# A change to a kernel

A Trainium2 kernel in raw Bass. Each change is traced through the code before it is run; then its result is given, and at the end why.

## The inputs

From the reference program:

~~~python
D_MODEL = 1024
BATCH = 1
SEQ = 256
DEPTH = 2
N_NSA_HEADS = 8
N_NSA_KV = 2
NSA_GROUP = N_NSA_HEADS // N_NSA_KV
N_SB_HEADS = 4
N_FOX_HEADS = 4
HEAD_DIM = D_MODEL // (N_NSA_HEADS + N_SB_HEADS + N_FOX_HEADS)
MIX_WIDTH = (N_NSA_HEADS + N_SB_HEADS + N_FOX_HEADS) * HEAD_DIM
ROPE_DIM = HEAD_DIM // 4
ROPE_THETA = 500000.0
CMP_BLOCK = 32
CMP_STRIDE = 16
CMP_HIDDEN = HEAD_DIM
SEL_BLOCK = 64
SEL_TOPK = 16
WINDOW = 512
Q_BLOCK = 128
SEL_Q_BLOCK = 32
MEM_LEN = 256
N_MEM_HEADS = 4
MEM_HEAD_DIM = 64
D_FF = 2816
CONV_WIDTH = 3
EPS = 1e-6
NSA_Q = N_NSA_HEADS * HEAD_DIM
NSA_KV = N_NSA_KV * HEAD_DIM
NSA_GATES = 3 * N_NSA_HEADS
SB_W = N_SB_HEADS * HEAD_DIM
FOX_W = N_FOX_HEADS * HEAD_DIM
IN_COLS = NSA_Q + 6 * NSA_KV + NSA_GATES + 3 * SB_W + 3 * FOX_W + N_FOX_HEADS
GRID_W = 64
CTX_LEN = 256
N_MIXERS = 2
RET_HEADS = 4
RET_QK_DIM = D_MODEL // RET_HEADS
RET_V_DIM = 2 * D_MODEL // RET_HEADS
RET_CHUNK = 128
DECAY_EXP_FWD = 5.0
DECAY_EXP_BWD = 5.5
def setup_inputs(seed=0):
    out = dict(first_inputs(seed))
    for name, value in second_inputs(seed + 1).items():
        if name != "x":
            out[name + "_2"] = value
    return out
def setup_inputs(seed=0):
    import zlib
    import numpy as np
    out = dict(_drawn_inputs(seed))
    spreads = {}
    factors = {'norm_mix': 3.144,
     'b_forget': 3.522,
     'cmp_pe_k': 8.0,
     'norm_cross': 8.0,
     'norm_mem': 8.0,
     'conv_b': 4.748,
     'norm_mix_2': 3.9,
     'norm_ffn_2': 6.535,
     'final_norm_2': 2.715}
    for name, (base, spread) in spreads.items():
        noise = np.random.default_rng([zlib.crc32(name.encode()), seed]).standard_normal(out[name].shape)
        drawn = base * np.exp(spread * noise) if base else spread * noise
        out[name] = __import__('jax').numpy.asarray(drawn.astype(out[name].dtype))
    for name, factor in factors.items():
        out[name] = (out[name] * factor).astype(out[name].dtype)
    return out
~~~

## The kernel

This version passes the check below. Parts that the changes do not touch are left out, as marked.

~~~python
import numpy as np
from contextlib import ExitStack
import concourse.bass as bass
from concourse import mybir
S = 256
D = 1024
KB = D // 128
DEPTH = 2
DH = 64
D_FF = 2816
FB = D_FF // 128
NC_BLK = 16
N_CMP = 15
CMP_L = 32
# ... lines 15 to 17 left out
PIECE = 1024
RING = 8
# ... lines 20 to 33 left out
def stage_table():
    table, r, p, j = [], 0, 0, 0
    for name, i, n, ada in STAGES:
        steps = n // 2
# ... lines 38 to 45 left out
TABLE, N_STREAM = stage_table()
# ... lines 47 to 58 left out
V_MIX = _take(2 * KB)
# ... lines 60 to 65 left out
V_PE = _take(DEPTH * 2 * CMP_L)
# ... lines 67 to 72 left out
NV = _v[0]
# ... lines 74 to 137 left out
        self.eng, self.sem, self.n, self.i, self.per = eng, sem, 0, None, 0
# ... lines 139 to 149 left out
def transformer(nc, xT_d, memT_d, ctxT_d, cond_d, stream_d, vecs_d, const_d, rope1_d, rope2_d, decay_d,
# ... lines 151 to 154 left out
    with ctx:
        def sb(name, shape, dt=F32):
            return ctx.enter_context(nc.sbuf_tensor(name, shape, dt))
        def sem(name):
            return ctx.enter_context(nc.semaphore(name))
# ... lines 160 to 162 left out
        WX = sb("WX", [128, PIECE], F32R)
# ... lines 164 to 166 left out
        AH, AL = AHs[:, :, :, 0:S], ALs[:, :, :, 0:S]
# ... lines 168 to 173 left out
        vecs = sb("vecs", [128, NV])
# ... lines 175 to 179 left out
        gw = sb("gw", [128, KB, 32])
        gwg = sb("gwg", [128, KB, 32])
# ... lines 182 to 197 left out
        cvs = sb("cv", [128, 2, S + 2])
        cv = cvs[:, :, 0:S]
# ... lines 200 to 208 left out
        def at(name, shape, kb, dt=F32):
            return nc.alloc_sbuf_tensor_at(name, shape, dt, offset=arena_at + kb * 1024)
        P = at("P", [128, 22, S], 0)
# ... lines 212 to 215 left out
        rows_k = at("rows_k", [128, CMP_L, 2 * NC_BLK], 44)
        PT = at("PT", [128, 2, 2, 512], 28)
        rope1 = at("rope1", [128, 2, S], 56)
        VCb = at("VCb", [128, 4, 128], 58)
        mq = at("mq", [128, 2, S], 60)
        sT = mq
# ... lines 222 to 228 stand in the diff
        FH = at("FH", [128, FB, S], 0, F32R)
        FL = at("FL", [128, FB, S], 22, F32R)
        Q2 = at("Q2", [128, 8, S], 0)
        G2 = at("G2", [128, 16, S], 8)
        K2 = at("K2", [128, 8, 2 * S], 24)
        W2 = at("W2", [128, RET_HEADS, 4, S], 24)
# ... lines 235 to 238 left out
        rope2 = at("rope2", [128, 4 * S], 56)
# ... lines 240 to 244 left out
        accs = ctx.enter_context(nc.psum_tensor("accs", [128, 4, 512], F32))
        projs = ctx.enter_context(nc.psum_tensor("projs", [128, 2, 512], F32))
        acc = [accs[:, i, :] for i in range(4)]
        proj = [projs[:, i, :] for i in range(2)]
        ob = [ctx.enter_context(nc.psum_tensor(f"ob{i}", [128, 512], F32)) for i in range(2)]
        misc = ob[1]
# ... lines 251 to 256 stand in the diff
            sem(n) for n in ("in_rope1", "in_rope2", "in_gw", "in_w1v", "in_w1k", "in_w2"))
        in_decay = [sem("in_decay0"), sem("in_decay1")]
        arrived = [sem(f"arrived{r}") for r in range(RING)]
        loaded = sem("loaded")
        consumed = sem("consumed")
        wh_ready = sem("wh_ready")
        mm_done = sem("mm_done")
        bank_free = [sem("bank_free0"), sem("bank_free1")]
        sq_ready, sq_used, rms_ready = sem("sq_ready"), sem("sq_used"), sem("rms_ready")
        t_ready, nh_ready, nl_ready = sem("t_ready"), sem("nh_ready"), sem("nl_ready")
        x_ready = sem("x_ready")
        a_chain, v_chain, p_chain = sem("a_chain"), sem("v_chain"), sem("p_chain")
# ... lines 269 to 275 stand in the diff
            sem(n) for n in ("kb_ready", "part_mm", "part_ready", "hid_mm", "hid_ready", "cmp_mm", "kc_ready", "vc_ready", "zero_ready"))
        st_mm, st_ready, cs_mm, cs_ready, ce_ready, pc_ready, pct_mm, pct_ready = (
            sem(n) for n in ("st_mm", "st_ready", "cs_mm", "cs_ready", "ce_ready", "pc_ready", "pct_mm", "pct_ready"))
        sc_ready, max_ready, exp_ready, p_ready, t_mm, pt_ready, pv_done = (
            sem(n) for n in ("sc_ready", "max_ready", "exp_ready", "p_ready", "t_mm", "pt_ready", "pv_done"))
        ln_ready, sp_ready, cut_ready = (sem(n) for n in ("ln_ready", "sp_ready", "cut_ready"))
        oh_ready, ol_ready = sem("oh_ready"), sem("ol_ready")
        tap_ready, silu_ready, prod_ready, fh_ready, fl2_ready = (
            sem(n) for n in ("tap_ready", "silu_ready", "prod_ready", "fh_ready", "fl2_ready"))
        in_cond, mod_ready, ret_sc, ret_w, ret_o, ret_g, ret_sq, ret_ms, ret_rms, ret_t, ret_h, ret_l = (
            sem(n) for n in ("in_cond", "mod_ready", "ret_sc", "ret_w", "ret_o", "ret_g", "ret_sq", "ret_ms", "ret_rms", "ret_t", "ret_h", "ret_l"))
        y_ready, out_done, ret_v = sem("y_ready"), sem("out_done"), sem("ret_v")
        both_ready = sem("both_ready")
        sum_ready, ms_done, gl_ready, gate_sum, conv_ready = (
            sem(n) for n in ("sum_ready", "ms_done", "gl_ready", "gate_sum", "conv_ready"))
        bank_done = sem("bank_done")
        still_ready = sem("still_ready")
# ... lines 293 to 301 left out
        def finish(units):
            for n, u in enumerate(units):
                u["ends"] = n + 1 == len(units) or units[n + 1]["b"] != u["b"]
                u["starts"] = n == 0 or units[n - 1]["b"] != u["b"]
            return units
        def count(units, kind):
            return sum(u["kind"] == kind for u in units)
        def tiles(un):
# ... lines 310 to 315 stand in the diff
            return mod[:, 48 * layer + KB * c:48 * layer + KB * c + KB]
        def is_first(step):
            return type(step) is int and step == 0
        def loop(eng, steps, step, chain=None, per=0, peel=0):
            for i in range(peel):
                step(i, False)
            if steps > 1:
# ... lines 323 to 326 left out
                if chain:
                    chain.leave(steps - 1)
            step(steps - 1, True)
        @block.sync
# ... lines 331 to 342 stand in the diff
                if r >= LAG:
                    sp.wait_ge(arrived[r - LAG], 16)
                    sp.sem_inc(loaded, 1)
            sp.dma_start(rope1[:], rope1_d).then_inc(in_rope1, 16)
            def ask(r, turn, s):
                sp.wait_ge(consumed, r - (RING - 1))
                sp.dma_start(ring[:, s, :], stream_d[r]).then_inc(arrived[s], 16)
                back = (s - LAG) % RING
                sp.wait_ge(arrived[back], turn * 16 + (16 if back < s else 0))
                sp.sem_inc(loaded, 1)
            full = N_STREAM // RING
# ... lines 354 to 358 left out
            for r in range(N_STREAM - LAG, N_STREAM):
                sp.wait_ge(arrived[r % RING], 16 * (r // RING + 1))
                sp.sem_inc(loaded, 1)
            for kb in range(KB):
                sp.wait_ge(y_ready, kb + 1)
                sp.dma_start(out_d[:, kb, :], ybuf[:, kb, :]).then_inc(out_done, 16)
            sp.wait_ge(out_done, 16 * KB)
        @block.scalar
        def _(act):
# ... lines 368 to 370 left out
            def split(r, s):
                act.wait_ge(loaded, r + 1)
                A(WH[:, s, :], ring[:, r % RING, :], ACT.Copy).then_inc(wh_ready, 1)
# ... lines 374 to 376 left out
            def split_both(r):
                act.wait_ge(loaded, r + 1)
                A(WH[:, 0, :], ring[:, r % RING, :], ACT.Copy).then_inc(wh_ready, 2)
            def weights(k, evac=None, per=0, peel=0, before=None, tail=None, after=None, evac_first=False, banks=True, late=None, raw=None):
                st = TABLE[k]
                def step(i, last):
                    if last and raw:
                        split_ahead(TABLE[k + 1]["r0"] + 1)
                        act.wait_ge(mm_done, i * 2 + (st["p0"] + 1))
                        split_both(TABLE[k + 1]["r0"])
                        raw()
                        return
                    if late and is_first(i):
                        late()
                    if late and is_first(i) and not last:
                        for s in range(2):
                            act.wait_ge(mm_done, st["p0"] + s + 1)
                            split(next_piece(st, i, s), s)
                        if evac:
                            evac(0, 0)
                        return
                    for s in range(2):
                        if last and s == 1 and tail:
                            tail()
                        act.wait_ge(mm_done, i * 2 + (st["p0"] + s + 1))
                        if before:
                            before(i, s)
                        if evac and evac_first:
                            evac(i, s)
                        if not last:
                            split(next_piece(st, i, s), s)
                        elif k + 1 < len(TABLE):
                            split(TABLE[k + 1]["r0"] + s, s)
                        if late and evac and s == 0 and type(i) is int and i == 1:
                            evac(0, 1)
                            continue
                        if late and evac and s == 1 and type(i) is int and i == 1:
                            evac(1, 0)
                        if evac and not evac_first:
                            evac(i, s)
# ... lines 417 to 424 left out
            def upper(step, count):
                act.wait_ge(prod_ready, count)
                A(FH[:, step, :], prod[:], ACT.Copy).then_inc(fh_ready, 1)
# ... lines 428 to 496 left out
            def attend(units):
                u0, U = n["u"], len(units)
                def exps(v):
                    u, un = u0 + v, units[v]
                    prob, score = prob_of(u), scores_of(u)
                    if un["kind"] == "stick":
# ... lines 503 to 507 left out
                        A(prob[:, :, 0:384], prob[:, :, 0:384], ACT.Ln, bias=1.0).then_inc(ln_ready, 1)
# ... lines 509 to 516 left out
                    ins.then_inc(exp_ready, 1)
                    n["soft"] += 1
                def turned_copy(v):
                    u, un = u0 + v, units[v]
                    act.wait_ge(t_mm, u + 1)
                    if u >= 2:
                        act.wait_ge(pv_done, u - 1)
                    w = 512 if un["kind"] == "full" else 384
# ... lines 525 to 531 stand in the diff
                    n["o"] += 1
                exps(0)
                for v in range(U):
# ... lines 535 to 537 left out
                    if v and units[v - 1]["ends"]:
                        out_block(v - 1)
                out_block(U - 1)
                n["u"] += U
            act.preload_act_table(ACT.Sqrt)
            for i in range(DEPTH):
# ... lines 544 to 551 stand in the diff
                    for kb in range(4, KB):
                        raw_high(gain, kb, 0)
                    split(0, 0)
                    act.wait_ge(loaded, 2)
                    A(WX[:], ring[:, 1, :], ACT.Copy).then_inc(wh_ready, 1)
                    act.wait_ge(in_ones, 16)
                    raw_squares()
                def memory_kv(step, s):
                    A((mq if step == 0 else mk)[:, s, :], proj[s][:, 0:S], ACT.Copy).then_inc(bank_free[s], 1)
                def turned_out(t, dst, bank):
                    act.wait_ge(turn_mm, 4 * i + t + 1)
                    A(dst, bank.rearrange("p (a n) -> p a n", a=4), ACT.Copy).then_inc(turned, 1)
                def memory_high(*blocks):
                    for kb in blocks:
                        high(n["scaled"], kb, sel=1)
# ... lines 567 to 579 stand in the diff
                    if step == 2:
                        swap(1, 1, 9, 2)
# ... lines 582 to 585 left out
                    if step == 0:
                        act.wait_ge(mm_done, TABLE[k0]["p0"])
                        act.dma_start(gw[:], gw_d[i]).then_inc(in_gw, 16)
# ... lines 589 to 595 left out
                    if step == 3 and i == 0:
                        root()
                        act.dma_start(crow[:], cond_d[0:1, :].to_broadcast([128, PIECE])).then_inc(in_cond, 16)
                        act.dma_start(crow_ctx[:], cond_d[1:2, :].to_broadcast([128, PIECE])).then_inc(in_cond, 16)
# ... lines 600 to 604 left out
                    if step == 5:
# ... lines 606 to 608 left out
                        A(csum[:], accs[:, 0:2, 0:DH], ACT.Copy).then_inc(part_ready, 1)
                        memory_high(0, 1)
                    if step == 6:
# ... lines 612 to 616 left out
                        A(hidk[:], acc[2][0:64, 2 * NC_BLK:4 * NC_BLK].rearrange("p (g n) -> p g n", g=2), ACT.Silu).then_inc(hid_ready, 1)
# ... lines 618 to 666 left out
                def up(step, s):
# ... lines 668 to 681 left out
                    if s == 1:
                        act.wait_ge(conv_ready, step * 2 + (n["conv"] + 1))
                        A(cv[:, 0, :], cv[:, 0, :], ACT.Silu).then_inc(silu_ready, 1)
# ... lines 685 to 694 left out
            def second_ffn(k, layer):
                def swiglu(step, s):
                    if s == 0:
                        if is_first(step):
                            act.preload_act_table(ACT.Silu)
                        act.wait_ge(bank_free[0], step + (n["q"] + 2))
                        A(cv[:, 0, :], cv[:, 0, :], ACT.Silu, bias=cvs[:, 0, S:S + 1]).then_inc(silu_ready, 1)
# ... lines 702 to 710 left out
            def gained_square(kb):
                act.wait_ge(sq_used, 8 * n["norm"] + kb + 5)
                A(scr1[:, kb % 4, :], x[:, kb, :], ACT.Square, scale=vecs[:, V_FINAL1 + kb:V_FINAL1 + kb + 1]).then_inc(sq_ready, 1)
# ... lines 714 to 728 left out
            n["x"] += 8
            def swap(rot, steps):
# ... lines 731 to 739 stand in the diff
                if step in (0, 1):
                    act.wait_ge(in_ctx, 16)
# ... lines 742 to 749 left out
            def gate(i, s):
                A(G2[:, i * 2 + s, :], proj[s][:, 0:S], ACT.Silu).then_inc(bank_free[s], 1)
# ... lines 752 to 755 left out
            def keys(i, s):
                A(K2[:, i * 2 + s, :], proj[s][:], ACT.Copy, scale=256 ** -0.5).then_inc(bank_free[s], 1)
# ... lines 758 to 762 left out
            def ret_root(h):
                act.wait_ge(ret_ms, h + 1)
                A(rms[:], proj[0][:, 0:S], ACT.Sqrt, bias=eps, scale=1.0 / 512).then_inc(ret_rms, 1)
            def ret_high(h):
                act.wait_ge(ret_t, h + 1)
                A(GH[:, 4 * h:4 * h + 4, :], G2[:, 4 * h:4 * h + 4, :], ACT.Copy).then_inc(ret_h, 1)
            def values(i, s):
                h, part = divmod(2 * i + s, 4)
                if part == 3:
                    for t in range(2):
                        A(V2[:, h % 2, t, :], acc[t], ACT.Copy).then_inc(ret_v, 1)
            def heads(i, s):
                h, part = divmod(2 * i + s, 4)
# ... lines 776 to 810 left out
        def _(dve):
# ... lines 812 to 845 left out
            def weights(k, evac=None, per=0, peel=False, before=None, gate=None, into_x=False, after=None, raw=None, ahead=None, late=None):
                st = TABLE[k]
                def part(i, last):
                    def ada(a):
# ... lines 850 to 950 left out
            def low(m, kb, sel=0, shift=None):
                dve.wait_ge(nh_ready, 8 * m + kb + 1)
                hi = AH[:, kb, sel, :].bitcast(F32)
# ... lines 954 to 973 left out
            def attend(units):
# ... lines 975 to 983 left out
                def second(v):
                    u, un = u0 + v, units[v]
                    prob = prob_of(u)
# ... lines 987 to 992 left out
                    dve.wait_ge(exp_ready, n["soft"] + 1)
# ... lines 994 to 1024 left out
            dve.wait_ge(setup_v, 3)
            dve.sem_inc(bank_free[0], 1)
            dve.sem_inc(bank_free[1], 1)
# ... lines 1028 to 1034 stand in the diff
                    split(0, 0, 0)
# ... lines 1036 to 1043 stand in the diff
                    dve.wait_ge(cos_done, 4 * i + part + 1)
                    V.tensor_tensor(P[:, b0:b0 + nb, :], P[:, b0:b0 + nb, :], cv[:, 0:nb, :], ALU.add).then_inc(rope_done, 1)
                    dve.wait_ge(rope_done, 4 * i + part + 1)
                def memory_scaled(*blocks):
                    for kb in blocks:
                        scaled(n["split"], memT, gain_m, kb, rstd_m)
                def memory_low(*blocks):
# ... lines 1051 to 1080 stand in the diff
                        V.scalar_tensor_tensor(out=fa[:], in0=fu[:], scalar=-1.0, in1=fu[:], op0=ALU.mult, op1=ALU.max).then_inc(fa_ready, 1)
                        memory_low(0, 1)
                        memory_scaled(4, 5)
# ... lines 1084 to 1098 left out
                    if step == 9:
# ... lines 1100 to 1106 left out
                        V.tensor_tensor(cs[:], cs[:], cmx[:].unsqueeze(3).to_broadcast([128, 2, 8, NC_BLK]), ALU.subtract).then_inc(cs_ready, 1)
                    if step == 10:
# ... lines 1109 to 1113 left out
                        V.tensor_tensor(cs[:], cs[:], cmx[:].unsqueeze(3).to_broadcast([128, 2, 8, NC_BLK]), ALU.mult).then_inc(pc_ready, 1)
                def mixed(step, s):
# ... lines 1116 to 1121 left out
                    ins.then_inc(bank_free[s], 1)
# ... lines 1123 to 1191 left out
            def second_ffn(k, layer):
                def product(step, s):
                    V.tensor_tensor(cvs[:, s, :], bank(step, s)[:, 0:S + 2], rstd1[:], ALU.mult).then_inc(bank_free[s], 1)
                    if s == 1:
                        dve.wait_ge(bank_free[1], step + (n["q"] + 2))
# ... lines 1197 to 1207 left out
                if layer == 0:
                    weights(k + 1, gate=mod_of(layer, 5), into_x=True, raw=(gs[:, 2, :], 0, mod_of(1, 0)), ahead=lambda: modulations(1))
# ... lines 1210 to 1217 stand in the diff
                dve.wait_ge(cos_done, 4 * DEPTH + rot + 1)
                V.tensor_tensor(what[:, 2 * h:2 * h + 2, 0:S], what[:, 2 * h:2 * h + 2, 0:S], cv[:], ALU.add).then_inc(rope_done, 1)
                dve.wait_ge(rope_done, 4 * DEPTH + rot + 1)
            def context(step):
                if step == 0:
                    dve.wait_ge(in_rope2, 16)
                    for kb in range(KB):
                        V.scalar_tensor_tensor(out=x[:, kb, :], in0=x[:, kb, :], scalar=vecs[:, V_FINAL1 + kb:V_FINAL1 + kb + 1], in1=rstd[:],
# ... lines 1226 to 1234 stand in the diff
                if step in (6, 8):
                    for kb in range(2 * step - 12, 2 * step - 8):
# ... lines 1237 to 1240 left out
            weights(K, after=context)
            weights(K + 1, after=lambda step: context(4 + step))
# ... lines 1243 to 1251 stand in the diff
                dve.wait_ge(ret_sc, h + 1)
                dve.wait_ge(in_decay[h % 2], 16 * (h // 2 + 1))
                for b in range(2):
                    V.tensor_tensor(W2[:, h, 2 * b:2 * b + 2, :].rearrange("p a n -> p (a n)"), proj[b],
# ... lines 1256 to 1262 left out
            def normed(h):
# ... lines 1264 to 1266 left out
                V.tensor_tensor(g4, g4, rstd[:].unsqueeze(1).to_broadcast([128, 4, S]), ALU.mult).then_inc(ret_t, 1)
# ... lines 1268 to 1271 left out
            def values(i, s):
                h, part = divmod(2 * i + s, 4)
                if part == 3:
                    for t in range(2, 4):
                        V.tensor_copy(V2[:, h % 2, t, :], acc[t]).then_inc(ret_v, 1)
            def heads(i, s):
# ... lines 1278 to 1286 stand in the diff
                if part == 3:
                    if h + 1 < RET_HEADS:
                        decayed(h + 1)
                    gated(h)
                if part == 0 and h:
                    normed(h - 1)
# ... lines 1293 to 1302 left out
            def conv_in(i, s):
                V.tensor_tensor(cvs[:, s, :], bank(i, s)[:, 0:S + 2], rstd1[:], ALU.mult).then_inc(bank_free[s], 1)
                if s == 1:
                    dve.wait_ge(bank_free[1], i + (n["q"] + 2))
# ... lines 1307 to 1323 left out
            def conv_gate(i, s):
                V.tensor_tensor(cvs[:, s, :], proj[s][:, 0:S + 2], rstd1[:], ALU.mult).then_inc(bank_free[s], 1)
                dve.wait_ge(bank_free[s], i + (n["q"] + 2))
# ... lines 1327 to 1336 left out
            norm(x, vecs[:, V_FINAL:V_FINAL + KB], final=(ybuf, y_ready))
        @block.gpsimd
        def _(pool):
            G = nc.gpsimd
            G.memset(still[:], 0.0).then_inc(still_ready, 1)
# ... lines 1342 to 1348 stand in the diff
            q = 0
            for i in range(DEPTH):
                def compressed_rows(which, blk, out):
                    pe0 = V_PE + (2 * i + which) * CMP_L
                    for g in range(2):
                        own = slice(64 * g, 64 * g + 64)
                        src = P[own, blk, :].rearrange("p (n r) -> p r n", r=16)
                        for half in range(2):
                            ins = G.tensor_tensor(out[own, 16 * half:16 * half + 16, NC_BLK * g:NC_BLK * g + N_CMP], src[:, :, half:half + N_CMP],
                                                  vecs[own, pe0 + 16 * half:pe0 + 16 * half + 16].unsqueeze(2).to_broadcast([64, 16, N_CMP]),
                                                  ALU.add)
# ... lines 1360 to 1369 stand in the diff
                cosine(0, 8, 1)
                cosine(1, 9, 2)
                pool.wait_ge(cos_done, 4 * i + 2)
                pool.wait_ge(rope_done, 4 * i + 1)
# ... lines 1374 to 1386 left out
                with pool.Fori(0, FB) as step:
                    pool.wait_ge(fh_ready, step + (n["fh"] + 1))
                    G.tensor_tensor(FL[:, bass.ds(step, 1), :].squeeze(1), prod[:], FH[:, bass.ds(step, 1), :].squeeze(1).bitcast(F32),
                                    ALU.subtract).then_inc(fl2_ready, 1)
                n["fh"] += FB
            pool.wait_ge(in_rope2, 16)
# ... lines 1393 to 1399 stand in the diff
            pool.wait_ge(mm_done, TABLE[DEPTH * len(FIRST) + 6]["p0"])
            G.memset(CU[:, :, 0:1], 0.0).then_inc(p_chain, 1)
            G.memset(CU[:, :, S + 1:S + 2], 0.0).then_inc(p_chain, 1)
# ... lines 1403 to 1405 left out
        def _(pe):
            T = nc.tensor
            n = dict(norm=0, split=0, raw=0, q=0, u=0, soft=0, o=0, bank=0)
            def mm(out, lhsT, rhs, start, stop):
                return T.matmul(out, lhsT, rhs, start=start, stop=stop, skip_group_check=True)
            def turn_over(count, bank=ob[0]):
                for _ in range(count):
                    mm(bank[:], still[:, 0:128], still[:], True, True)
            def upper(s, t):
                return WH[:, s, 128 * t:128 * t + 128]
# ... lines 1416 to 1430 left out
            def make(k, hi, lo, w=S, fresh=False, after=None, raw=False):
                st = TABLE[k]
# ... lines 1433 to 1443 stand in the diff
                        pe.wait_ge(consumed, piece_place(st, i, s) + 1)
                        for kb in range(KB):
                            ins = mm(banks[s][:, 0:w], lower(s, kb), hi(kb), False, kb == KB - 1)
                        ins.then_inc(mm_done, 1)
                def first_step():
                    pe.wait_ge(wh_ready, st["p0"] + 2)
                    for s in range(2):
                        pe.wait_ge(bank_free[s], q)
                    for kb in range(KB):
                        pe.wait_ge(nh_ready, normed + kb + 1)
                        for s in range(2):
                            mm(proj[s][:, 0:w], upper(s, kb), hi(kb), kb == 0, False)
                        pe.wait_ge(nl_ready, normed + kb + 1)
                        for s in range(2):
                            mm(proj[s][:, 0:w], upper(s, kb), lo(kb), False, False)
                    for s in range(2):
                        pe.wait_ge(consumed, piece_place(st, 0, s) + 1)
                        for kb in range(KB):
                            ins = mm(proj[s][:, 0:w], lower(s, kb), hi(kb), False, kb == KB - 1)
                        ins.then_inc(mm_done, 1)
# ... lines 1464 to 1475 stand in the diff
                            mm(proj[s][:, 0:w], upper(0, kb) if s == 0 else WX[:, 128 * kb:128 * kb + 128], lo(kb), False, False)
                    summed(0)
                    summed(1)
                    for s in range(2):
                        pe.wait_ge(consumed, piece_place(st, 0, s) + 1)
                        for kb in range(KB):
                            if s == 0 and kb == 5:
                                pe.wait_ge(sum_ready, n["raw"] + 1)
                                mm(misc[:, S:2 * S], ones, rms[:], True, True).then_inc(ms_done, 1)
                            ins = mm(proj[s][:, 0:w], lower(s, kb), hi(kb), False, kb == KB - 1)
# ... lines 1486 to 1492 stand in the diff
                    first_step()
                elif alone:
                    step(0)
# ... lines 1496 to 1508 stand in the diff
                n["q"] += st["steps"]
            def add(k, hi, lo, after_first=None, until=None):
                st = TABLE[k]
                def half(t):
                    return acc[t // 2][:, t % 2 * S:t % 2 * S + S]
                def step(i, first):
                    for s in range(2):
                        pe.wait_ge(wh_ready, i * 2 + (st["p0"] + s + 1))
                        for t in range(8):
                            mm(half(t), upper(s, t), hi(i, s), first and s == 0 and t % 2 == 0, False)
                            mm(half(t), upper(s, t), lo(i, s), False, False)
                        pe.wait_ge(consumed, piece_place(st, i, s) + 1)
                        for t in range(8):
                            ins = mm(half(t), lower(s, t), hi(i, s), False, False)
                        ins.then_inc(mm_done, 1)
                def last_step(i, first):
                    for s in range(2):
                        pe.wait_ge(wh_ready, i * 2 + (st["p0"] + s + 1))
# ... lines 1527 to 1562 left out
            def attend(units, before=None, fill=0):
                u0, U = n["u"], len(units)
                softs = [n["soft"] + sum(w["kind"] != "stick" for w in units[:v + 1]) for v in range(U)]
                both = (0, 64)
                def scores(v):
                    u, un = u0 + v, units[v]
                    score = scores_of(u)
                    if v >= 2:
                        pe.wait_ge(exp_ready, softs[v - 2])
# ... lines 1572 to 1595 left out
                def turn(v):
                    u, un = u0 + v, units[v]
                    prob = prob_of(u)
                    if un["kind"] == "stick":
                        pe.wait_ge(cut_ready, sum(w["kind"] == "stick" for w in units[:v + 1]) + n["stick"])
                        for g in range(2):
                            bank, sp = scores_of(u)[:, g, :], prob[:, g, :]
                            mm(bank[:, 0:256], const[:, C_NTRI:C_NTRI + 128], sp[:, 0:256], False, False)
                            mm(bank[:, 256:384], const[:, C_NTRI:C_NTRI + 128], sp[:, 256:384], False, False)
                            mm(bank[:, 128:256], const[:, C_NONE:C_NONE + 128], sp[:, 256:384], False, False)
                        for g in range(2):
                            bank = scores_of(u)[:, g, :]
                            mm(bank[:, 0:128], identb[:], mkqb[:], False, False)
                            ins = mm(bank[:, 256:384], identb[:], mkqb[:], False, True)
# ... lines 1610 to 1621 stand in the diff
                    bank = ob[(n["o"]) % 2]
                    if un["starts"]:
# ... lines 1624 to 1627 left out
                    pe.wait_ge(pt_ready, u + 1)
# ... lines 1629 to 1632 left out
                    for g in range(2):
                        ins = mm(bank[64 * g:64 * g + 64, q0:256], vt[:, un["v"] + 1, 64 * g:64 * g + 64], PT[:, u % 2, g, 256:512 - q0], False, True)
                    ins.then_inc(pv_done, 1)
                    if un["ends"]:
                        n["o"] += 1
# ... lines 1638 to 1643 stand in the diff
                    turn(v)
                    if v:
# ... lines 1646 to 1658 left out
            for i in range(DEPTH):
# ... lines 1660 to 1680 left out
                def aside(step):
# ... lines 1682 to 1689 left out
                    if step == 4:
                        pe.wait_ge(gwg_ready, i + 1)
# ... lines 1692 to 1827 left out
            for p in range(16):
                h, part = divmod(p, 4)
# ... lines 1830 to 1866 left out
def outputs_first(w):
    kb, nb = w.shape[0] // 128, w.shape[1] // 128
# ... lines 1869 to 1875 left out
def layout(inp):
# ... lines 1877 to 1909 left out
    ada = np.concatenate([pieces["ada", i] for i in range(DEPTH)])
    for at, (name, i, n, per_step) in enumerate(STAGES):
        assert len(pieces[name, i]) == n, (name, len(pieces[name, i]), n)
        st, w = TABLE[at], pieces[name, i]
        stream[st["r0"]], stream[st["r0"] + 1] = w[0], w[1]
        for step in range(st["steps"]):
# ... lines 1916 to 1921 left out
    for at, name in ((V_MIX, "norm_mix"), (V_CROSS, "norm_cross"), (V_MEM, "norm_mem"), (V_FFN, "norm_ffn"),
                     (V_CW, "conv_w"), (V_CB, "conv_b"), (V_ADAB, "ada_b_2"),
                     (V_MIX2, "norm_mix_2"), (V_FFN2, "norm_ffn_2"), (V_CW2, "conv_w_2")):
# ... lines 1925 to 1927 left out
    for i in range(DEPTH):
        for which, name in ((0, "cmp_pe_k"), (1, "cmp_pe_v")):
            at = V_PE + (2 * i + which) * CMP_L
# ... lines 1931 to 1934 left out
    gw = np.stack([np.concatenate([a["w_in"][i][:, 1280:1304], a["w_in"][i][:, f0:], np.zeros((D, 4), np.float32)], 1)
# ... lines 1936 to 1938 left out
    return dict(xT=features_first(a["x"][0]), memT=features_first(a["mem"][0]), ctxT=features_first(a["ctx_2"][0]),
                cond=np.ascontiguousarray(np.stack([a["c_2"][0], a["c_ctx_2"]])), stream=stream, vecs=v, const=constants(), rope1=rope_first(), rope2=rope_second(), decay=decays().reshape(RET_HEADS, 128, 4 * S),
                gw=np.ascontiguousarray(gw), w1=np.ascontiguousarray(w1), w2=np.ascontiguousarray(w2))
# ... lines 1942 to 1952 left out
~~~

## The check

Each version is built for the chip and then run in the instruction-level simulator with its race detector on. The run must end, and the outputs must be finite and agree with the reference within bounds. A version can fail by a data race, a semaphore race, a deadlock, NaN or inf, wrong values, a read of memory that it has not written, or a refusal by the build. The simulator fills memory that was never written with NaN and refuses most reads of bytes that still belong to an earlier tile.

## Change 1, to the kernel above

~~~diff
--- before.py
+++ after.py
@@ -222,7 +222,7 @@
         mk = at("mk", [128, 2, S], 62)
         us = mk
         Vm = at("Vm", [128, 4, 128], 64)
-        swapped = at("swapped", [128, 2, S], 66)
+        swapped = [at("swapped0", [128, 2, S], 66), mq]
         cprod = at("cprod", [128, PIECE], 68)
         rows_v = at("rows_v", [128, CMP_L, 2 * NC_BLK], 72)
         crow_ctx = at("crow_ctx", [128, PIECE], 76)
@@ -251,6 +251,7 @@
         ident = const[:, C_ID:C_ID + 128]
         ones = const[:, C_ONES:C_ONES + 128]
         eps = const[:, C_EPS:C_EPS + 1]
+        in_gain = sem("in_gain")
         in_x, in_x2, in_mem, in_vec, in_ones, in_const, in_ctx = (
             sem(n) for n in ("in_x", "in_x2", "in_mem", "in_vec", "in_ones", "in_const", "in_ctx"))
         in_rope1, in_rope2, in_gw, in_w1v, in_w1k, in_w2 = (
@@ -269,7 +270,8 @@
         setup_a, setup_v, setup_p = sem("setup_a"), sem("setup_v"), sem("setup_p")
         gwg_ready, gate_mm, gates_ready, fa_ready, fl_ready, fw_ready, cc_mm, cc_ready = (
             sem(n) for n in ("gwg_ready", "gate_mm", "gates_ready", "fa_ready", "fl_ready", "fw_ready", "cc_mm", "cc_ready"))
-        in_swap, swap_used, cos_done, rope_done = sem("in_swap"), sem("swap_used"), sem("cos_done"), sem("rope_done")
+        in_swap = [sem("in_swap0"), sem("in_swap1")]
+        swap_used, cos_done, rope_done = sem("swap_used"), sem("cos_done"), sem("rope_done")
         swap_zero = sem("swap_zero")
         turn_mm, turned = sem("turn_mm"), sem("turned")
         kb_ready, part_mm, part_ready, hid_mm, hid_ready, cmp_mm, kc_ready, vc_ready, zero_ready = (
@@ -310,6 +312,8 @@
             return ((0, 0, 256), (1, 256, 256)) if un["kind"] == "full" else ((0, 0, 128), (1, 128, 256))
         def scores_of(u):
             return accs[:, 2 * (u % 2):2 * (u % 2) + 2, :]
+        def turned_of(u, un):
+            return scores_of(u) if un["kind"] == "full" else projs
         def prob_of(u):
             return scr[:, 4 * (u % 2):4 * (u % 2) + 4, :].rearrange("p (g a) n -> p g (a n)", g=2)
         def mod_of(layer, c):
@@ -331,12 +335,13 @@
         def _(sp):
             early = C_EPS + 1
             sp.dma_start(const[:, 0:early], const_d[:, 0:early]).then_inc(in_ones, 16)
+            sp.dma_start(vecs[:, V_MIX:V_MIX + KB], vecs_d[:, V_MIX:V_MIX + KB]).then_inc(in_gain, 16)
             sp.dma_start(x[:, 0:4, :], xT_d[:, 0:4, :]).then_inc(in_x, 16)
             sp.dma_start(x[:, 4:8, :], xT_d[:, 4:8, :]).then_inc(in_x2, 16)
-            sp.dma_start(vecs[:], vecs_d).then_inc(in_vec, 16)
             for r in range(RING):
                 sp.dma_start(ring[:, r, :], stream_d[r]).then_inc(arrived[r], 16)
                 if r == 2:
+                    sp.dma_start(vecs[:, V_MIX + KB:], vecs_d[:, V_MIX + KB:]).then_inc(in_vec, 16)
                     sp.dma_start(const[:, early:], const_d[:, early:]).then_inc(in_const, 16)
                 if r == 3:
                     sp.dma_start(memT[:], memT_d).then_inc(in_mem, 16)
@@ -525,7 +530,7 @@
                     if un["kind"] == "stick":
                         A(PT[:, u % 2, :, 0:w], scores_of(u)[:, :, 0:w], ACT.Exp).then_inc(pt_ready, 1)
                     else:
-                        A(PT[:, u % 2, :, 0:w], projs[:, :, 0:w], ACT.Copy).then_inc(pt_ready, 1)
+                        A(PT[:, u % 2, :, 0:w], turned_of(u, un)[:, :, 0:w], ACT.Copy).then_inc(pt_ready, 1)
                 def out_block(v):
                     act.wait_ge(pv_done, u0 + v + 1)
                     A(AH[:, units[v]["b"], 0, :], ob[n["o"] % 2][:, 0:S], ACT.Copy).then_inc(oh_ready, 1)
@@ -544,8 +549,8 @@
                 k0 = i * len(FIRST)
                 if i == 0:
                     gain = vecs[:, V_MIX:V_MIX + KB]
+                    act.wait_ge(in_gain, 16)
                     act.wait_ge(in_x, 16)
-                    act.wait_ge(in_vec, 16)
                     for kb in range(4):
                         raw_high(gain, kb, 0)
                     act.wait_ge(in_x2, 16)
@@ -567,13 +572,13 @@
                 def swap(part, step, b0, nb):
                     for s in range(2):
                         act.wait_ge(bank_free[s], n["q"] + step + 2)
-                    if i or part:
-                        act.wait_ge(swap_used, 4 * i + part)
+                    if i or part > 1:
+                        act.wait_ge(swap_used, 4 * i + part - 1)
                     else:
-                        act.wait_ge(swap_zero, 1)
+                        act.wait_ge(swap_zero, 2)
                     for r in (0, 64):
                         for dst, src in ((r, r + 8), (r + 8, r)):
-                            act.dma_start(swapped[dst:dst + 8, 0:nb, :], P[src:src + 8, b0:b0 + nb, :]).then_inc(in_swap, 16)
+                            act.dma_start(swapped[part % 2][dst:dst + 8, 0:nb, :], P[src:src + 8, b0:b0 + nb, :]).then_inc(in_swap[part % 2], 16)
                 def aside(step):
                     if step == 1:
                         swap(0, 0, 8, 1)
@@ -731,9 +736,9 @@
                 what, h = (Q2, K2)[rot // 4], rot % 4
                 for s in range(2):
                     act.wait_ge(bank_free[s], n["q"] + steps + 1)
-                act.wait_ge(swap_used, 4 * DEPTH + rot)
+                act.wait_ge(swap_used, 4 * DEPTH + rot - 1)
                 for dst, src in ((0, 64), (64, 0)):
-                    act.dma_start(swapped[dst:dst + 64, :, :], what[src:src + 64, 2 * h:2 * h + 2, 0:S]).then_inc(in_swap, 16)
+                    act.dma_start(swapped[rot % 2][dst:dst + 64, :, :], what[src:src + 64, 2 * h:2 * h + 2, 0:S]).then_inc(in_swap[rot % 2], 16)
             def context(step):
                 if step < 4:
                     swap(step, step + 1)
@@ -1028,7 +1033,7 @@
             for i in range(DEPTH):
                 k0 = i * len(FIRST)
                 if i == 0:
-                    dve.wait_ge(in_vec, 16)
+                    dve.wait_ge(in_gain, 16)
                     dve.wait_ge(in_x, 16)
                     dve.wait_ge(in_x2, 16)
                     raw_lows(vecs[:, V_MIX:V_MIX + KB], 0)
@@ -1036,8 +1041,8 @@
                     split_ahead(1, 1)
                 gain_m = vecs[:, V_MEM + i * KB:V_MEM + (i + 1) * KB]
                 def sine(part, nb):
-                    dve.wait_ge(in_swap, 64 * (4 * i + part + 1))
-                    V.tensor_tensor(cv[:, 0:nb, :], swapped[:, 0:nb, :],
+                    dve.wait_ge(in_swap[part % 2], 64 * (2 * i + part // 2 + 1))
+                    V.tensor_tensor(cv[:, 0:nb, :], swapped[part % 2][:, 0:nb, :],
                                     rope1[:, 1, :].unsqueeze(1).to_broadcast([128, nb, S]), ALU.mult).then_inc(swap_used, 1)
                     dve.wait_ge(swap_used, 4 * i + part + 1)
                 def turned_by(part, b0, nb):
@@ -1051,30 +1056,31 @@
                     for kb in blocks:
                         low(n["split"], kb, sel=1)
                 def aside(step):
-                    if step == 2:
+                    if step == 3:
+                        dve.wait_ge(in_gw, 16 * (i + 1))
+                        V.tensor_tensor(gwg[:], gw[:], vecs[:, V_MIX + i * KB:V_MIX + i * KB + KB].unsqueeze(2).to_broadcast([128, KB, 32]),
+                                        ALU.mult).then_inc(gwg_ready, 1)
                         if i == 0:
                             dve.wait_ge(in_rope1, 16)
                         sine(0, 1)
                         turned_by(0, 8, 1)
-                    if step == 3:
-                        sine(1, 2)
-                        turned_by(1, 9, 2)
-                        dve.wait_ge(in_gw, 16 * (i + 1))
-                        V.tensor_tensor(gwg[:], gw[:], vecs[:, V_MIX + i * KB:V_MIX + i * KB + KB].unsqueeze(2).to_broadcast([128, KB, 32]),
-                                        ALU.mult).then_inc(gwg_ready, 1)
                         if i == 0:
                             root(rstd_m)
                     if step == 4:
-                        sine(2, 2)
-                        turned_by(2, 0, 2)
+                        if i == 0:
+                            dve.wait_ge(in_vec, 16)
+                        sine(1, 2)
+                        turned_by(1, 9, 2)
                         memory_scaled(0, 1)
                         dve.wait_ge(gate_mm, i + 1)
                         V.tensor_tensor(prod[:], ob[0][:, 0:S], rstd, ALU.mult).then_inc(gl_ready, 1)
                     if step == 5:
+                        sine(2, 2)
+                        turned_by(2, 0, 2)
+                        memory_scaled(2, 3)
+                    if step == 6:
                         sine(3, 2)
                         turned_by(3, 2, 2)
-                        memory_scaled(2, 3)
-                    if step == 6:
                         dve.wait_ge(gates_ready, i + 1)
                         chain.link(V.tensor_tensor(fu[:], ob[0][:, 0:56].rearrange("p (t c) -> p t c", t=2)[:, :, 24:28],
                                                    vecs[:, V_BF + 4 * i:V_BF + 4 * i + 4].unsqueeze(1).to_broadcast([128, 2, 4]), ALU.add))
@@ -1210,8 +1216,8 @@
                 else:
                     weights(k + 1, gate=mod_of(layer, 5), into_x=True)
             def sine(rot):
-                dve.wait_ge(in_swap, 64 * 4 * DEPTH + 32 * (rot + 1))
-                V.tensor_tensor(cv[:], swapped[:], rope2[:, 2 * S:4 * S].rearrange("p (a n) -> p a n", a=2), ALU.mult).then_inc(swap_used, 1)
+                dve.wait_ge(in_swap[rot % 2], 64 * 2 * DEPTH + 32 * (rot // 2 + 1))
+                V.tensor_tensor(cv[:], swapped[rot % 2][:], rope2[:, 2 * S:4 * S].rearrange("p (a n) -> p a n", a=2), ALU.mult).then_inc(swap_used, 1)
                 dve.wait_ge(swap_used, 4 * DEPTH + rot + 1)
             def turned_by(rot):
                 what, h = (Q2, K2)[rot // 4], rot % 4
@@ -1226,9 +1232,8 @@
                                                op0=ALU.mult, op1=ALU.mult).then_inc(x_ready, 1)
                     n["x"] += KB
                 if 2 <= step <= 5:
+                    sine(step - 2)
                     turned_by(step - 2)
-                if 1 <= step <= 4:
-                    sine(step - 1)
                 if step == 3:
                     root(rstd_m)
                     dve.wait_ge(in_ctx, 16)
@@ -1243,9 +1248,8 @@
             n["split"] += 1
             def keys(step):
                 if step >= 2:
+                    sine(step + 2)
                     turned_by(step + 2)
-                if step >= 1:
-                    sine(step + 3)
             weights(K + 2, after=keys)
             n["q"] += 4 + 8 + 4
             def decayed(h):
@@ -1278,9 +1282,10 @@
                 h, part = divmod(2 * i + s, 4)
                 if h == 0:
                     if part == 0:
+                        sine(6)
                         turned_by(6)
+                    if part == 1:
                         sine(7)
-                    if part == 1:
                         turned_by(7)
                     if part == 2:
                         decayed(0)
@@ -1342,7 +1347,8 @@
             n = dict(fh=0)
             links = 0
             stick = 0
-            G.memset(swapped[:], 0.0).then_inc(swap_zero, 1)
+            for buf in swapped:
+                G.memset(buf[:], 0.0).then_inc(swap_zero, 1)
             G.memset(rows_k[:], 0.0).then_inc(zero_ready, 1)
             G.memset(rows_v[:], 0.0).then_inc(zero_ready, 1)
             pool.wait_ge(zero_ready, 2)
@@ -1360,10 +1366,12 @@
                             ins.then_inc(kb_ready, 1)
                     pool.wait_ge(kb_ready, 8 * i + (4 if which else 8))
                 def cosine(part, b0, nb):
-                    pool.wait_ge(in_swap, 64 * (4 * i + part + 1))
+                    pool.wait_ge(in_swap[part % 2], 64 * (2 * i + part // 2 + 1))
                     G.tensor_tensor(P[:, b0:b0 + nb, :], P[:, b0:b0 + nb, :],
                                     rope1[:, 0, :].unsqueeze(1).to_broadcast([128, nb, S]), ALU.mult).then_inc(cos_done, 1)
                 pool.wait_ge(bank_free[1], q + 2)
+                if i == 0:
+                    pool.wait_ge(in_vec, 16)
                 compressed_rows(1, 15, rows_v)
                 if i == 0:
                     pool.wait_ge(in_rope1, 16)
@@ -1393,7 +1401,7 @@
             rot = 0
             for what in (Q2, K2):
                 for h in range(RET_HEADS):
-                    pool.wait_ge(in_swap, 64 * 4 * DEPTH + 32 * (rot + 1))
+                    pool.wait_ge(in_swap[rot % 2], 64 * 2 * DEPTH + 32 * (rot // 2 + 1))
                     G.tensor_tensor(what[:, 2 * h:2 * h + 2, 0:S], what[:, 2 * h:2 * h + 2, 0:S],
                                     rope2[:, 0:2 * S].rearrange("p (a n) -> p a n", a=2), ALU.mult).then_inc(cos_done, 1)
                     rot += 1
@@ -1433,11 +1441,11 @@
                 q = n["q"] + 1
                 n["split"] += raw
                 normed = 8 * (n["split"] - 1)
-                def step(i, banks=proj, held=True):
+                def step(i, banks=proj, ago=0):
                     for s in range(2):
                         pe.wait_ge(wh_ready, i * 2 + (st["p0"] + s + 1))
-                        if held:
-                            pe.wait_ge(bank_free[s], i + q)
+                        if banks is proj:
+                            pe.wait_ge(bank_free[s], i + (q - ago))
                         for kb in range(KB):
                             mm(banks[s][:, 0:w], upper(s, kb), hi(kb), kb == 0, False)
                             mm(banks[s][:, 0:w], upper(s, kb), lo(kb), False, False)
@@ -1464,12 +1472,20 @@
                 def raw_step():
                     turn_over(2)
                     for s in range(2):
-                        pe.wait_ge(wh_ready, st["p0"] + s + 1)
+                        if k:
+                            pe.wait_ge(wh_ready, st["p0"] + s + 1)
                         pe.wait_ge(bank_free[s], q)
-                    for kb in range(KB):
-                        pe.wait_ge(nh_ready, normed + kb + 1)
+                    if k == 0:
                         for s in range(2):
-                            mm(proj[s][:, 0:w], upper(0, kb) if s == 0 else WX[:, 128 * kb:128 * kb + 128], hi(kb), kb == 0, False)
+                            pe.wait_ge(wh_ready, s + 1)
+                            for kb in range(KB):
+                                pe.wait_ge(nh_ready, kb + 1)
+                                mm(proj[s][:, 0:w], upper(0, kb) if s == 0 else WX[:, 128 * kb:128 * kb + 128], hi(kb), kb == 0, False)
+                    else:
+                        for kb in range(KB):
+                            pe.wait_ge(nh_ready, normed + kb + 1)
+                            for s in range(2):
+                                mm(proj[s][:, 0:w], upper(0, kb) if s == 0 else WX[:, 128 * kb:128 * kb + 128], hi(kb), kb == 0, False)
                     for kb in range(KB):
                         pe.wait_ge(nl_ready, normed + kb + 1)
                         for s in range(2):
@@ -1486,7 +1502,7 @@
                         ins.then_inc(mm_done, 1)
                     n["norm"] += 1
                     n["raw"] += 1
-                alone = min(2, st["steps"]) if raw else 1 if st["ada"] or fresh else 0
+                alone = min(3, st["steps"]) if raw else 1 if st["ada"] or fresh else 0
                 if raw:
                     raw_step()
                 elif fresh:
@@ -1496,13 +1512,16 @@
                 if after:
                     for i in range(st["steps"]):
                         if raw and i == 1:
-                            step(i, (acc[2], acc[3]), False)
+                            step(i, (acc[2], acc[3]))
+                        elif raw and i == 2:
+                            step(i, ago=1)
                         elif i >= alone:
                             step(i)
                         after(i)
                 else:
-                    if alone == 2:
-                        step(1, (acc[2], acc[3]), False)
+                    if alone == 3:
+                        step(1, (acc[2], acc[3]))
+                        step(2, ago=1)
                     if st["steps"] > alone:
                         with pe.Fori(alone, st["steps"]) as i:
                             step(i)
@@ -1610,12 +1629,12 @@
                         ins.then_inc(t_mm, 1)
                         return
                     pe.wait_ge(p_ready, softs[v])
-                    if u >= 1:
+                    if u >= 1 and un["kind"] != "full":
                         pe.wait_ge(pt_ready, u)
                     blocks = ((0, 0), (128, 256), (256, 128), (384, 384)) if un["kind"] == "full" else ((0, 0), (128, 128), (256, 256))
                     for g in range(2):
                         for src, dst in blocks:
-                            ins = T.transpose(projs[:, g, dst:dst + 128], prob[:, g, src:src + 128], ident)
+                            ins = T.transpose(turned_of(u, un)[:, g, dst:dst + 128], prob[:, g, src:src + 128], ident)
                     ins.then_inc(t_mm, 1)
                 def values(v):
                     u, un = u0 + v, units[v]
@@ -1638,6 +1657,9 @@
                 scores(0)
                 scores(1)
                 turn_over(fill, proj[0])
+                if units[0]["kind"] == "full":
+                    pe.wait_ge(exp_ready, softs[0])
+                    turn_over(fill, proj[0])
                 for v in range(U):
                     if v + 2 < U:
                         scores(v + 2)
~~~

### Trace

1. Hunks in order.
- `swapped` becomes two buffers: arena 66, and `mq` at arena 60, which is also `sT`.
- New `in_gain`. `in_swap` becomes a pair. New `turned_of` gives accs banks for "full", projs otherwise.
- SP loads `vecs[:, V_MIX:V_MIX+KB]` first and the rest at r == 2.
- ACT: `turned_copy` source; `in_gain` replaces `in_vec`; both `swap` functions wait one use less.
- DVE: `in_gain` at the start, `in_vec` at step 4; sine/turned_by regrouped one step later, in both halves.
- Pool: two memsets, an `in_vec` wait, split `in_swap` waits.
- PE: step 2 of a raw stage uses `ago=1`; raw_step for k == 0 goes s-outer; `alone` is 3; full transposes go to `turned_of` without the `pt_ready` wait; an extra `turn_over` for full.

2. Vecs split. Is any column read before its load? ACT `raw_high` and DVE `raw_lows` read V_MIX..V_MIX+8 after `in_gain` ≥ 16. DVE step 3, i=0 reads `V_MIX + i*KB`, the same eight columns. DVE `wait_ge(in_vec, 16)` stands before `memory_scaled(0, 1)`, the first V_MEM use printed, and before V_BF at step 6. Pool reads V_PE only after its own `in_vec` wait. Layer 1 gwg reads V_MIX+8.. after that DVE wait. ACT's printed V_FINAL1 read follows `sq_used` and much DVE work. The two slices cover everything only if V_MIX is column 0; the lines before `V_MIX = _take(2 * KB)` are left out, though it is the first printed take.

3. Swap counts, first half. Four DMAs per part give 64. Parts 0,2 go to sem 0, parts 1,3 to sem 1. Layer 0: part 0 waits 64, part 2 waits 128; layer 1: `64*(2+0+1)` = 192, then 256. Can part 2's increments meet part 0's wait? Swap(2) waits `swap_used ≥ 1`, and sine(0) itself waited for all 64. Pool's wait at 64 is therefore met by part 0's four DMAs only. Swap(3) waits `swap_used ≥ 2`, sine(1), the last reader of buffer 1. Layer 1 part 0 waits 3, sine(2); part 1 waits 4, sine(3). Each is the last sine on its buffer.

4. Zeros. `swap_zero ≥ 2` is waited on by parts 0 and 1 of layer 0, so both memsets precede both buffers' first DMAs. In layer 1 `mq` rows outside the swapped ones no longer hold zero: `memory_kv` has put finite values in all 128 partitions. Does that harm `cv`? Only 8 rows in each of four places carry rotation, so rope1's sine row must be zero elsewhere for the P rows to stay unrotated; `rope_first` is left out. The memset is needed so that the product reads only bytes that have been written, and finite times zero is zero. This closes on that reading of the table.

5. Alias with `sT`. Can `sT` be written before sine(3) of DVE step 6 reads `mq`? The score lines are left out. The compressed scores are read at DVE step 9. Queries are P blocks 0 to 3, rotated in place by parts 2 and 3, so scores computed on rotated queries must follow `rope_done` 4i+4, which follows sine(3). The wait itself is not printed. `memory_kv` belongs to another stage, after the first one.

6. Deadlock in the regrouped steps. DVE step 3: gwg needs `in_gw`, issued by ACT at step 0; sine(0) needs swap(0), ACT step 1; turned_by(0) needs Pool cosine(0), which needs `in_swap[0]` and `in_vec`. ACT swap(2) waits for sine(0), which precedes DVE `root(rstd_m)`, so ACT's root at step 3 is not behind a cycle. Swap(3) waits for sine(1), first in DVE step 4 after the vecs wait and before the `gate_mm` wait. PE aside(4) waits `gwg_ready`, issued at DVE step 3. Pool's `rope_done ≥ 4i+1` comes from DVE step 3. No cycle appears.

7. Second half. Each rot gives 32, so sem rot%2 reaches `64*2*2 + 32*(rot//2+1)`: 288 for rot 0 and 1, 384 for 6 and 7. Swap(rot) waits `8+rot-1`: rot 0 waits 7, layer 1's sine(2), last on buffer 0; rot 1 waits 8, sine(3). Rot 7 waits 14, the second half's sine(5). Sines now run at context(2..5) for rot 0..3, keys(2),(3) for 4,5, heads parts 0,1 for 6,7. ACT swap(6) waits for sine(4) at keys(2), whose matmuls need nothing ACT issues later. The old contents of `mq` were read by PE in the memory attention, whose results ACT has consumed long before. rope2 is 4096 bytes at 56, ending at 60 where `mq` starts. Whether a left-out second-half tensor covers 60 to 62 is not visible.

8. PE `ago=1`. A raw stage: step 0 uses proj, step 1 acc[2] and acc[3], step 2 proj again. With q=1, step 0 waits 1, step 2 waits `2+0` = 2, reached when step 0's evacuation has finished. Step 1's result stays in acc. Step 3 waits 4, that is after step 2's evacuation. Evacuations of one bank run in order (the Trainium skill's PSUM page states that ScalarE and VectorE queues are strict FIFO), so 2 is step 0's increment. Does a raw stage of exactly two steps lose step 1? `alone == 3` would be false and the Fori skipped. The stage list is left out; the printed raw targets are wide input and conv projections.

9. raw_step, k == 0. `normed` is 8*(1-1) = 0, so `kb + 1` agrees. s=0 waits `wh_ready ≥ 1`, ACT's `split(0, 0)`; s=1 waits 2, the WX copy. Each bank starts at its own kb == 0; the lo and lower passes come after, without start. Correct sums.

10. Full transposes into accs. `scores(v + 2)` is issued before `turn(v)` and uses the same two banks. Would turn(v) destroy scores(v+2)? With U ≥ 3 yes. "full" means 256 by 256 without causal cutting, which is the memory attention: 4 heads, two per unit (`g` 0, 1), so U = 2 and `v + 2 < U` never holds. The stick units already accumulate into `scores_of(u)` inside turn.

11. Order for those banks at U = 2. `p_ready` follows DVE's `exp_ready` wait, so ACT's exp read and DVE's maximum read are over before the transposes write. ACT reads after `t_mm ≥ u+1`. Unit 1's transposes use the other bank pair, so dropping `pt_ready` collides with nothing; PT reuse keeps `pv_done`. The following `add` overwrites acc, but PE passed `pt_ready ≥ u+1` in values for both units. fp32 transposes into fp32 PSUM are legal, and no accumulation into those banks is pending.

12. Extra `turn_over`. It writes proj[0] after `exp_ready ≥ softs[0]`. ACT's `exps(0)` needs no PE work after `scores(0)`, already issued. For full units nobody reads projs now, and the same write stood just before. No cycle or collision.

13. Weighing. The riskiest new access is the full transpose into `scores_of(u)`, closed by `if v + 2 < U` with two memory units and by `p_ready`. Next is `mq` as a swap buffer, closed by the swap_used counts but resting partly on unseen arena placement and the `sT` wait. No printed line shows a fault; the forecast is that it passes, with a data race on `mq` as the leading alternative.

Verdict before the run: it passes the check (chance of passing: 80 in 100).

### Result

The version passed the check.

## Why change 1 passed

A near version failed with a semaphore race:

~~~text
SemaphoreRace: DVE (I-2614) waits for semaphore $151 in_swap >= 64, which can be met by Activation (I-305) (incremented it to 16), Activation (I-306) (incremented it to 32), Activation (I-307) (incremented it to 48), Activation (I-308) (incremented it to 64) and also by Activation (I-323) (incremented it to 80), Activation (I-324) (incremented it to 96), Activation (I-325) (incremented it to 112), Activation (I-326) (incremented it to 128): on hardware the wait may pass after either.
~~~

From that version to this one:

~~~diff
--- before.py
+++ after.py
@@ -271,5 +271,6 @@
         gwg_ready, gate_mm, gates_ready, fa_ready, fl_ready, fw_ready, cc_mm, cc_ready = (
             sem(n) for n in ("gwg_ready", "gate_mm", "gates_ready", "fa_ready", "fl_ready", "fw_ready", "cc_mm", "cc_ready"))
-        in_swap, swap_used, cos_done, rope_done = sem("in_swap"), sem("swap_used"), sem("cos_done"), sem("rope_done")
+        in_swap = [sem("in_swap0"), sem("in_swap1")]
+        swap_used, cos_done, rope_done = sem("swap_used"), sem("cos_done"), sem("rope_done")
         swap_zero = sem("swap_zero")
         turn_mm, turned = sem("turn_mm"), sem("turned")
@@ -578,5 +579,5 @@
                     for r in (0, 64):
                         for dst, src in ((r, r + 8), (r + 8, r)):
-                            act.dma_start(swapped[part % 2][dst:dst + 8, 0:nb, :], P[src:src + 8, b0:b0 + nb, :]).then_inc(in_swap, 16)
+                            act.dma_start(swapped[part % 2][dst:dst + 8, 0:nb, :], P[src:src + 8, b0:b0 + nb, :]).then_inc(in_swap[part % 2], 16)
                 def aside(step):
                     if step == 1:
@@ -738,5 +739,5 @@
                 act.wait_ge(swap_used, 4 * DEPTH + rot - 1)
                 for dst, src in ((0, 64), (64, 0)):
-                    act.dma_start(swapped[rot % 2][dst:dst + 64, :, :], what[src:src + 64, 2 * h:2 * h + 2, 0:S]).then_inc(in_swap, 16)
+                    act.dma_start(swapped[rot % 2][dst:dst + 64, :, :], what[src:src + 64, 2 * h:2 * h + 2, 0:S]).then_inc(in_swap[rot % 2], 16)
             def context(step):
                 if step < 4:
@@ -1041,5 +1042,5 @@
                 gain_m = vecs[:, V_MEM + i * KB:V_MEM + (i + 1) * KB]
                 def sine(part, nb):
-                    dve.wait_ge(in_swap, 64 * (4 * i + part + 1))
+                    dve.wait_ge(in_swap[part % 2], 64 * (2 * i + part // 2 + 1))
                     V.tensor_tensor(cv[:, 0:nb, :], swapped[part % 2][:, 0:nb, :],
                                     rope1[:, 1, :].unsqueeze(1).to_broadcast([128, nb, S]), ALU.mult).then_inc(swap_used, 1)
@@ -1216,5 +1217,5 @@
                     weights(k + 1, gate=mod_of(layer, 5), into_x=True)
             def sine(rot):
-                dve.wait_ge(in_swap, 64 * 4 * DEPTH + 32 * (rot + 1))
+                dve.wait_ge(in_swap[rot % 2], 64 * 2 * DEPTH + 32 * (rot // 2 + 1))
                 V.tensor_tensor(cv[:], swapped[rot % 2][:], rope2[:, 2 * S:4 * S].rearrange("p (a n) -> p a n", a=2), ALU.mult).then_inc(swap_used, 1)
                 dve.wait_ge(swap_used, 4 * DEPTH + rot + 1)
@@ -1366,5 +1367,5 @@
                     pool.wait_ge(kb_ready, 8 * i + (4 if which else 8))
                 def cosine(part, b0, nb):
-                    pool.wait_ge(in_swap, 64 * (4 * i + part + 1))
+                    pool.wait_ge(in_swap[part % 2], 64 * (2 * i + part // 2 + 1))
                     G.tensor_tensor(P[:, b0:b0 + nb, :], P[:, b0:b0 + nb, :],
                                     rope1[:, 0, :].unsqueeze(1).to_broadcast([128, nb, S]), ALU.mult).then_inc(cos_done, 1)
@@ -1401,5 +1402,5 @@
             for what in (Q2, K2):
                 for h in range(RET_HEADS):
-                    pool.wait_ge(in_swap, 64 * 4 * DEPTH + 32 * (rot + 1))
+                    pool.wait_ge(in_swap[rot % 2], 64 * 2 * DEPTH + 32 * (rot // 2 + 1))
                     G.tensor_tensor(what[:, 2 * h:2 * h + 2, 0:S], what[:, 2 * h:2 * h + 2, 0:S],
                                     rope2[:, 0:2 * S].rearrange("p (a n) -> p a n", a=2), ALU.mult).then_inc(cos_done, 1)
~~~

The easiest break is the early wait. Buffer 1 lets the four DMAs of part 1 start once `swap_zero` reaches 2, without waiting for `sine(0)`. In the near version they raised the same `in_swap` as part 0. The message shows it: DVE I-2614 waits for 64, which I-305 to I-308 can meet (16 to 64), and so can I-323 to I-326 (80 to 128). These are likely parts 0 and 1 of layer 0.

The rule comes from the message: a wait must not be satisfiable by increments other than those it is meant for, unless they are ordered after the wait or after the increments it counts. The DMA page of the Trainium skill gives the chip's side. DMAs in flight on one semaphore can fill each other's count before the first data has landed.

Here `then_inc(in_swap[part % 2], 16)` separates the parts, and the waits become `64 * (2 * i + part // 2 + 1)`. Part 2 is the next to raise semaphore 0. It first waits for `swap_used` 1, which `sine(0)` gives after seeing all 64. The second half repeats this with 32 per rotation and `4 * DEPTH + rot - 1`: rotation 2 waits for 9, the sine of rotation 0.

The old single buffer was safe with one semaphore, because `act.wait_ge(swap_used, 4 * i + part)` held each part until the previous sine.

The trace in hindsight. The forecast was right. Step 3 decided it: it asked whether part 2's increments can meet part 0's wait and closed that with `swap_used ≥ 1`; step 7 did the same for the second half. Step 1 has a false phrase: "sine/turned_by regrouped one step later, in both halves". In the second half only the sines move; `turned_by(step - 2)`, `turned_by(step + 2)`, `turned_by(6)` and `turned_by(7)` keep their places. Steps 2, 4, 5, 7, 8 and 10 rested partly on left-out lines: column 0 for V_MIX, zero rows of the sine table, the order before `sT`, tensors over arena 60 to 62, stage lengths, and U = 2. The pass shows that none of these fails in the simulator, not that each reason given is the true one.

To carry over. When one staging buffer becomes two and a DMA's reuse wait is loosened by one use, check for every wait on the arrival semaphore whether the next transfer can now raise it while ordered neither after that wait nor after the increments it counts; here one semaphore per buffer keeps the counts apart.
